# A change to a kernel

A Trainium2 kernel in Tile. Each change is traced through the code before it is run; then its result is given, and at the end why.

## The inputs

From the reference program:

~~~python
D_MODEL = 1024
BATCH = 1
SEQ = 512
DEPTH = 2
GRID_W = 64
CTX_LEN = 256
Q_BLOCK = 128
ROPE_BASE = 10000.0
LN_EPS = 1e-5
RMS_EPS = 1e-6
MLA_HEADS = 8
MLA_Q_RANK = 256
MLA_KV_RANK = 128
MLA_NOPE_DIM = 64
MLA_ROPE_DIM = 32
MLA_V_DIM = 64
MLA_SCALE = (MLA_NOPE_DIM + MLA_ROPE_DIM) ** -0.5
HG_HEADS = 4
HG_KEY_DIM = 128
HG_VAL_DIM = 128
HG_CHUNK = 64
HG_SCALE = HG_KEY_DIM ** -0.5
DIFF_HEADS = 4
DIFF_HEAD_DIM = 64
DIFF_V_DIM = 2 * DIFF_HEAD_DIM
DIFF_SCALE = DIFF_HEAD_DIM ** -0.5
BRANCH_WIDTH = 512
N_BRANCHES = 3
FF_HIDDEN = -(-8 * D_MODEL // (3 * 256)) * 256
DEEPNORM_ALPHA = (2 * DEPTH) ** 0.25
DEEPNORM_BETA = (8 * DEPTH) ** -0.25
IN_SPLITS = (
    MLA_Q_RANK, MLA_KV_RANK, MLA_ROPE_DIM,
    HG_HEADS * HG_KEY_DIM, HG_HEADS * HG_KEY_DIM,
    HG_HEADS * HG_KEY_DIM, HG_HEADS * HG_VAL_DIM,
    HG_HEADS * HG_VAL_DIM,
    DIFF_HEADS * 2 * DIFF_HEAD_DIM, DIFF_HEADS * 2 * DIFF_HEAD_DIM, DIFF_HEADS * DIFF_V_DIM,
)
~~~

The reference program's inputs, by name, type and shape:

~~~text
x: float32 [1, 512, 1024]
c: float32 [1, 1024]
ctx: float32 [1, 256, 1024]
c_ctx: float32 [1024]
w_mod: float32 [2, 1024, 6144]
b_mod: float32 [2, 6144]
w_in: float32 [2, 1024, 4512]
mla_q_norm: float32 [2, 256]
mla_kv_norm: float32 [2, 128]
w_uq: float32 [2, 256, 768]
w_ukv: float32 [2, 128, 1024]
hg_lb_logits: float32 [2, 2, 512]
hg_norm: float32 [2, 128]
diff_lambda: float32 [2, 4, 64]
diff_subln: float32 [2, 128]
w_branch: float32 [2, 3, 512, 1024]
w_gate: float32 [2, 3, 1024, 1024]
b_gate: float32 [2, 3, 1024]
w_o: float32 [2, 1024, 1024]
ln1_g: float32 [2, 1024]
ln1_b: float32 [2, 1024]
w_ff1: float32 [2, 1024, 5632]
w_ff2: float32 [2, 2816, 1024]
ln2_g: float32 [2, 1024]
ln2_b: float32 [2, 1024]
~~~

## The kernel

This version passes the check below. Parts that the changes do not touch are left out, as marked.

~~~python
import math
from contextlib import ExitStack
import numpy as np
import concourse.bass as bass
import concourse.tile as tile
from concourse import mybir
from concourse._compat import with_exitstack
F32 = mybir.dt.float32
F32R = mybir.dt.float32r
U8 = mybir.dt.uint8
AF = mybir.ActivationFunctionType
ALU = mybir.AluOpType
AX = mybir.AxisListType
P = 128
D = 1024
NK = 8
TX, TC, T = 512, 256, 768
XO = TC
DEPTH = 2
FF = 2816
NFF = FF // P
LN_EPS, RMS_EPS = 1e-5, 1e-6
ALPHA = (2 * DEPTH) ** 0.25
MLA_SCALE = 96 ** -0.5
DIFF_SCALE = 64 ** -0.5
HG_SCALE = 128 ** -0.5
NLEV = 7
LOADAHEAD = 3.0
MODJ = 2
O_HQ, O_FF, O_FB, O_HI, O_HG, O_DQ, O_DK, O_DV = 416, 928, 1440, 1952, 2464, 2976, 3488, 4000
GX, GC = (XO, TX), (0, TC)
XT = [2, 3, 4, 5]
CT = [0, 1]
def mmcost(n):
    return max(n, 250) * 0.000422
def rope_tables(rot):
    rows, gw = TX // 64, 64
    row, col = np.meshgrid(np.arange(rows, dtype=np.float32), np.arange(gw, dtype=np.float32), indexing="ij")
    nf = rot // 4
    inv = (np.float32(10000.0) ** (-np.arange(nf, dtype=np.float32) / np.float32(nf))).astype(np.float32)
    ang = np.concatenate([row.reshape(-1, 1) * inv, col.reshape(-1, 1) * inv], axis=-1).astype(np.float32)
    return np.cos(ang).astype(np.float32), np.sin(ang).astype(np.float32)
def const_arrays():
# ... lines 44 to 49 left out
        same = (i[:, None] // (2 * b)) == (i[None, :] // (2 * b))
# ... lines 51 to 53 left out
    c, s = rope_tables(64)
    rd = np.zeros((P, 2, TX), np.float32)
    for h in range(2):
        rd[64 * h:64 * h + 32, 0] = c.T
        rd[64 * h + 32:64 * h + 64, 0] = c.T
        rd[64 * h:64 * h + 32, 1] = -s.T
        rd[64 * h + 32:64 * h + 64, 1] = s.T
    out["k_rope_d"] = rd.reshape(P, 2 * TX)
    c, s = rope_tables(32)
    rm = np.zeros((P, TX), np.float32)
    rm[64:80] = c.T
    rm[80:96] = c.T
# ... lines 66 to 86 left out
    def __init__(self, clock, eng):
        self.clock, self.eng = clock, eng
    def __getattr__(self, op):
        def call(*a, **k):
            self.clock.note(self.eng, op, a, k)
            return getattr(getattr(self.clock.nc, self.eng), op)(*a, **k)
        return call
class Clock:
    def __init__(self, nc):
        self.nc = nc
        self.at = dict(tensor=0.0, vector=0.0, scalar=0.0, gpsimd=0.0, sync=0.0)
        self.busy = []
        self.wrote, self.used, self.prev, self.rings = {}, {}, {}, {}
        for e in ("tensor", "vector", "scalar", "gpsimd", "sync"):
            setattr(self, e, Port(self, e))
    def ring(self, key, bufs, tile):
        r = self.rings.setdefault(key, [])
        name = tile.tensor.name
        r.append(name)
        if len(r) > bufs:
            self.prev[name] = r[-bufs - 1]
        return tile
    @staticmethod
    def spans(ap):
        dims = [list(d) for d in ap.ap]
        pitch = dims[0][0]
        lo = ap.offset % pitch if pitch > 0 else ap.offset
        dims = sorted((d for d in dims[1:] if d[0] > 0 and d[1] > 1), reverse=True)
        outer = [0]
        if len(dims) > 1 and dims[0][1] <= 8:
            st, n = dims.pop(0)
            outer = [st * i for i in range(n)]
        ext = sum(st * (n - 1) for st, n in dims)
# ... lines 120 to 122 left out
    def over(self, log, ap, eng=None):
        t = 0.0
        ws = log.get(ap.tensor.name)
        if ws:
            for a, b in self.spans(ap):
                for x, y, e, g in ws:
                    if e > t and x <= b and a <= y and g != eng:
                        t = e
        return t
    def ready(self, *aps):
        return max(self.over(self.wrote, ap) for ap in aps)
    def freed(self, *aps):
        return max(self.over(self.used, ap) for ap in aps)
    def whole(self, name):
        return max([w[2] for w in self.used.get(name, ())], default=0.0)
    def next(self, key, bufs):
        r = self.rings.get(key, ())
        return self.whole(r[-bufs]) if len(r) >= bufs else 0.0
    def mark(self, log, ap, end, eng):
        ws = log.setdefault(ap.tensor.name, [])
        for a, b in self.spans(ap):
            ws[:] = [w for w in ws if not (a <= w[0] and w[1] <= b and w[2] <= end)]
            ws.append((a, b, end, eng))
    def transfer(self, t, c):
        for i, (a, b) in enumerate(self.busy):
            if a >= t + c:
                self.busy.insert(i, (t, t + c))
                break
            t = max(t, b)
        else:
            self.busy.append((t, t + c))
        self.busy = self.busy[-100:]
        return t + c
# ... lines 156 to 188 left out
    def __init__(self, t):
        self.t = t
class Need:
    def __init__(self, tok):
        self.tok = tok
class Job:
    def __init__(self, body, load=None, n=0, eng="vector", cost=0.0):
        self.body, self.load, self.n, self.eng, self.cost = body, load, n, eng, cost
        self.raw = self.hi = self.lo = None
        self.defer = self.late = False
        self.conv = None
        self.hold = False
class Kern:
    def __init__(self, ctx, tc, I, out):
        self.ctx, self.tc, self.I, self.out = ctx, tc, I, out
        self.nc = self.ck = Clock(tc.nc)
        self.cnt = 0
        self.done = set()
        ec = ctx.enter_context
        self.cp = ec(tc.tile_pool(name="const", bufs=1))
        self.wp = ec(tc.tile_pool(name="wp", bufs=2, reuse_waits="tile"))
        self.hp = ec(tc.tile_pool(name="hp", bufs=2, reuse_waits="tile"))
        self.sp = ec(tc.tile_pool(name="sp", bufs=22, reuse_waits="tile"))
        self.smp = ec(tc.tile_pool(name="smp", bufs=16, reuse_waits="tile"))
        self.pp = ec(tc.tile_pool(name="pp", bufs=2, space=bass.MemoryType.PSUM, reuse_waits="tile"))
        self.dp = ec(tc.tile_pool(name="dp", bufs=1, space=bass.MemoryType.DRAM))
        self.kp = self.fp = None
        self.kctx = self.fctx = None
        self.jobs, self.side, self.every, self.tick = [], [], 0, 0
        self.jpos = 0
        self.cur = None
        self.wjobs = []
        self.wload = self.wconv = 0
        self.rawout = [0, 0, 0]
        self.loflip = 0
        self.modq = []
        self.b1q = []
    def nm(self, s):
        self.cnt += 1
        return f"{s}{self.cnt}"
    def slab(self, dt=F32):
        return self.sp.tile([P, T], dt, tag="s", name=self.nm("s"))
    def k6(self, shape, dt=F32):
        return self.ck.ring("k", 8, self.kp.tile(shape, dt, tag="k", name=self.nm("k")))
    def sm(self, n):
        return self.smp.tile([P, n], F32, tag=f"sm{n}", bufs=12 if n <= 2 else 3, name=self.nm("sm"))
    def bank(self):
        return self.ck.ring("b", 4, self.pp.tile([P, 512], F32, tag="b", bufs=4, name=self.nm("b")))
    def sbank(self):
        return self.ck.ring("S", 2, self.pp.tile([P, 1024], F32, tag="S", bufs=2, name=self.nm("S")))
    def dram(self, shape):
        return self.dp.tile(shape, F32, name=self.nm("d"))
    def ln4(self):
        return self.fp.tile([P, D], F32, tag="ln", bufs=6, name=self.nm("ln"))
    def openF(self):
        self.fctx = ExitStack()
        self.fp = self.fctx.enter_context(self.tc.tile_pool(name=self.nm("F"), bufs=4, reuse_waits="tile"))
    def closeF(self):
        self.fctx.close()
        self.fp = None
    def openM(self):
        self.kctx = ExitStack()
        self.kp = self.kctx.enter_context(self.tc.tile_pool(name=self.nm("M"), bufs=8, reuse_waits="tile"))
    def closeM(self):
        self.kctx.close()
        self.kp = None
    def add(self, job):
        if self.side and job.load is not None and self.every:
            self.tick += 1
            while self.tick >= self.every and self.side:
                self.tick -= self.every
                j = self.side.pop(0)
                self._add(j)
                while self.side and self.side[0].load is None:
                    self._add(self.side.pop(0))
        self._add(job)
    def _add(self, job):
        self.jobs.append(job)
        if job.load is not None:
            job.widx = len(self.wjobs)
            self.wjobs.append(job)
    def flush_side(self):
        while self.side:
            self._add(self.side.pop(0))
    def pump(self, force=False):
        while self.wload < len(self.wjobs):
            j = self.wjobs[self.wload]
            if j.conv is not None and not j.hold:
                if self.rawout[2] == 2:
                    return
                pool, j.rk, tag, bufs = self.fp, 2, "ln", 6
            elif self.rawout[0] < 3:
                pool, j.rk, tag, bufs = self.wp, 0, "wr", 3
            elif j.late and self.fp is not None and self.rawout[1] < 1:
                pool, j.rk, tag, bufs = self.fp, 1, "wrf", 1
            else:
                return
# ... lines 286 to 288 left out
            j.raw = self.ck.ring(tag, bufs, pool.tile([P, D], F32, tag=tag, bufs=bufs, name=self.nm("wr")))
            j.load(j.raw)
            self.wload += 1
    def split_w(self, hi, lo, raw, eng=None):
        nc = self.nc
        nc.scalar.copy(hi, raw)
        (eng or nc.vector).tensor_tensor(lo, raw, hi.bitcast(F32), ALU.subtract)
    def do_conv(self, upto):
        self.pump()
        while self.wconv < min(upto, len(self.wjobs)):
            j = self.wjobs[self.wconv]
            if j.raw is None and (j.conv is None or j.hold):
                self.pump(True)
            if j.conv is not None:
                if j.raw is None:
                    return
                j.conv(j)
# ... lines 306 to 310 left out
            j.hi = self.ck.ring("wh", 3, self.wp.tile([P, D], F32R, tag="wh", bufs=3, name=self.nm("wh")))
            j.lo = self.ck.ring("wl", 3, self.wp.tile([P, D], F32R, tag="wl", bufs=3, name=self.nm("wl")))
# ... lines 313 to 316 left out
    def ahead(self, i, n):
        while n and i + 1 < len(self.wjobs):
            i += 1
            n -= self.wjobs[i].conv is None
        return i + 1
    def dstep(self):
        if self.cur is None:
            if self.jpos >= len(self.jobs):
                return None
            job = self.jobs[self.jpos]
            self.jpos += 1
            if job.load is not None:
                self.do_conv(self.ahead(job.widx, 1))
            self.cur = (job, job.body(job), [0], [None], self.jpos - 1)
            self.spent = 0.0
        job, gen, n, need, _ = self.cur
        if need[0] is not None:
            if need[0] not in self.done:
                return None
# ... lines 336 to 338 left out
        if self.modq and self.ck.ready(self.modq[0][0]()) <= self.ck.at["tensor"]:
            self.modq.pop(0)[1]()
        if job.load is not None and n[0] == 2 and not job.defer:
            self.do_conv(self.ahead(job.widx, 2))
        try:
# ... lines 344 to 354 left out
    def until(self, tok):
        while tok not in self.done:
            c = self.dstep()
            assert c is not None, (tok, self.cur and self.cur[3])
    def weave(self, lgen):
        owed = 0.0
        for r in lgen:
# ... lines 362 to 365 left out
            if isinstance(r, At):
                while self.ck.at["tensor"] < r.t - 0.1 and self.dstep() is not None:
                    pass
                continue
            owed += r
            while owed > 0.3:
                c = self.dstep()
                if c is None:
                    owed = 0.0
                    break
                owed -= c
    def drain(self):
        while self.jpos < len(self.jobs) or self.cur is not None:
            c = self.dstep()
            assert c is not None, self.cur[3]
    def split(self, hi, lo, src, lo_eng=None):
        nc = self.nc
        nc.scalar.copy(hi, src)
        (lo_eng or nc.vector).tensor_tensor(lo, src, hi.bitcast(F32), ALU.subtract)
    def mm3(self, out, lh, ll, rh, rl, first, last):
        nc = self.nc
        nc.tensor.matmul(out, lh, rh, start=first, stop=False)
        nc.tensor.matmul(out, lh, rl, start=False, stop=False)
        nc.tensor.matmul(out, ll, rh, start=False, stop=last)
    def fm_body(self, nk, rhs, groups, evac, m=P, wofs=0, needs=None):
        def body(job):
            hi = job.hi[:].rearrange("p (k n) -> p k n", k=NK)
            lo = job.lo[:].rearrange("p (k n) -> p k n", k=NK)
            yield from self.fm_groups(lambda k: (hi[:, wofs + k, :m], lo[:, wofs + k, :m]), nk, rhs, groups, evac, m, needs)
        return body
    def fm_groups(self, wt, nk, rhs, groups, evac, m=P, needs=None):
# ... lines 397 to 408 left out
    def hrhs(self, h):
        hi, lo = h
        return lambda k, o, n: (hi[:, k, o:o + n], lo[:, k, o:o + n])
    def load_fm(self, w, kt):
        def load(raw):
            n = w.shape[1]
            self.nc.sync.dma_start(
                raw[:].rearrange("p (k n) -> p k n", k=NK)[:, :kt, :n], w.rearrange("(k p) n -> p k n", p=P))
        return load
    def setup(self):
        nc, I, cp = self.nc, self.I, self.cp
        self.ident = cp.tile([P, P], F32, name="ident")
# ... lines 421 to 425 left out
        nc.tensor.transpose(ps[:, :16], rows[:16, :P], self.ident[:16, :16])
        sg = self.sm(16)
        nc.scalar.activation(sg[:], ps[:, :16], AF.Sigmoid)
        ca = self.cact = cp.tile([P, 16], F32, name="cact")
        nc.vector.tensor_mul(ca[:], ps[:, :16], sg[:])
        self.mc = [cp.tile([P, 4, NK, 2], F32, name=f"mc{l}") for l in range(DEPTH)]
        self.ab = {}
        self.c4 = cp.tile([P, NK, 4], F32R, name="c4")
# ... lines 434 to 437 left out
    def setup_rows(self):
        nc, I, cp = self.nc, self.I, self.cp
        dma = nc.gpsimd.dma_start
        self.vec = cp.tile([P, 8], F32, name="vec")
        dma(self.vec[:], I["k_vec"])
        self.sel = cp.tile([5, 2], F32, name="sel")
# ... lines 444 to 456 left out
    def setup_cols(self):
        nc, cp = self.nc, self.cp
        self.mhalf = cp.tile([P, 8], F32, name="mhalf")
        nc.vector.memset(self.mhalf[:], -0.5)
        cv = self.colv = cp.tile([P, 240], F32, name="colv")
# ... lines 462 to 471 left out
        self.e2 = cp.tile([P, 2, 2], F32R, name="e2")
        nc.scalar.copy(self.e2[:].rearrange("p a b -> p (a b)"), e2[:])
    def setup_late(self):
        nc, I, cp = self.nc, self.I, self.cp
        self.mask = cp.tile([P, NLEV, P], U8, name="mask")
        mv = self.mask[:].rearrange("p a b -> p (a b)")
# ... lines 478 to 481 left out
        self.rm = cp.tile([P, TX], F32, name="rm")
        nc.sync.dma_start(self.rm[:], I["k_rope_m"])
        self.rk = cp.tile([P, 4, 2, 32], F32, name="rk")
# ... lines 485 to 487 left out
        def t8(s):
            return cp.tile([P, 2, 4], F32, name=s)
# ... lines 490 to 504 left out
        for l in range(DEPTH):
# ... lines 506 to 514 left out
            nl = cp.tile([P, 1], F32, name=f"nlam{l}")
# ... lines 516 to 518 left out
            sg = cp.tile([P, 1], F32, name=f"subg{l}")
            nc.vector.tensor_scalar(sg[:], self.colv[:, 120 + l:121 + l], 1.0 - li, None, ALU.mult)
            self.subg.append(sg)
    def mod_block(self, l, blk, direct=False):
        nc, I = self.nc, self.I
        st = {}
# ... lines 525 to 548 left out
            def load(raw):
                nc.sync.dma_start(raw[:].rearrange("p (k n) -> p k n", k=2), w.rearrange("(k p) n -> p k n", p=P))
# ... lines 551 to 577 left out
    def mod_block_v(self, l, blk):
        nc, I = self.nc, self.I
        st = {}
        sec, half = blk // 2, blk % 2
        def fin():
            if sec in (2, 5):
                st["gs"] = gs = self.bc()
                nc.sync.dma_start(gs[:2, 512:], I["b_mod"][l:l + 1, blk * 512:(blk + 1) * 512].to_broadcast([2, 512]))
            hi, lo = (self.fp.tile([P, D], F32R, tag="ln", bufs=6, name=self.nm("ln")) for _ in range(2))
            acc = st["acc"]
            self.split(hi[:], lo[:], acc[:])
            st["hl"] = hi, lo
# ... lines 590 to 602 left out
        def post2():
            gs = st["gs"]
            p2 = self.bank()
            for q in range(4):
                nc.tensor.transpose(p2[:, q * 2:q * 2 + 2], gs[:2, q * P:(q + 1) * P], self.ident[:2, :2])
            si = {0: 0, 1: 1, 3: 2, 4: 3}[sec]
            dst = self.mc[l][:, si, half * 4:half * 4 + 4, :]
            nc.vector.tensor_tensor(dst, p2[:, :8].rearrange("p (q e) -> p q e", q=4),
                                    self.colv[:, l * 48 + blk * 4:l * 48 + blk * 4 + 4].unsqueeze(2).to_broadcast([P, 4, 2]), ALU.add)
            if si in (1, 3):
                nc.vector.tensor_scalar(dst, dst, 1.0, None, ALU.add)
            self.done.add(f"mod{l}_{blk}")
        def mk(u):
            w = I["w_mod"][l][u * 256:(u + 1) * 256, blk * 512:(blk + 1) * 512]
            def load(raw):
                nc.sync.dma_start(raw[:].rearrange("p (k n) -> p k n", k=2), w.rearrange("(k p) n -> p k n", p=P))
# ... lines 619 to 633 left out
            def body(job):
                yield 0.0
                if u == 3:
                    self.modq += [(lambda: st["acc"], fin), (lambda: st["hl"][1], post)]
                    if sec not in (2, 5):
                        self.modq.append((lambda: st["gs"], post2))
# ... lines 640 to 643 left out
    def mod_flush(self):
        def body(job):
            while self.modq:
                self.modq.pop(0)[1]()
                yield 0.4
            yield 0.1
        return [Job(body)]
    def affine(self, key, l, which, ln):
# ... lines 652 to 658 left out
        A, B = (self.cp.tile([P, NK, 2], F32, name=self.nm("ab")) for _ in range(2))
# ... lines 660 to 663 left out
    def mod_tile(self, key, t, xo, h):
        nc = self.nc
        hx = self.ln4()
        for g in range(2):
            yield from self.mod_half(key, t, xo, h, g, hx[:, g * 512:(g + 1) * 512], nc.scalar)
    def mod_half(self, key, t, xo, h, g, hx, eng):
        nc = self.nc
        cx = 0 if t in XT else 1
        A, B = self.ab[key]
# ... lines 673 to 690 left out
    def new_h(self):
        return [self.hp.tile([P, NK, T], F32R, tag="h", name=self.nm("h")) for _ in range(2)]
    def b1_load(self, l, u, dma):
        raw = self.bc()
        dma(raw[:, :832].rearrange("p (k n) -> p k n", k=2), self.I["w_in"][l][u * 256:(u + 1) * 256, 0:416].rearrange("(k p) n -> p k n", p=P))
        return raw
    def b1_conv(self, raw):
        for k in range(2):
            hi, lo = self.slab(F32R), self.slab(F32R)
            self.split_w(hi[:, :416], lo[:, :416], raw[:, k * 416:(k + 1) * 416])
            self.b1w.append((hi, lo))
# ... lines 702 to 709 left out
        sp = self.sbank()
# ... lines 711 to 725 left out
        rs = self.sm(2)
# ... lines 727 to 755 left out
    def b1_finish(self, l):
        yield At(max(self.ck.ready(self.b1q[0][3]), self.ck.next("b", 4)))
        self.b1_post()
        o = 0 if l == 0 else XO
        self.cqT = []
        for j in range(3):
            hi, lo = self.slab(F32R), self.slab(F32R)
            oo = o if j < 2 else 0
            self.split(hi[:, oo:], lo[:, oo:], self.cr[j][:, oo:])
            self.cqT.append((hi, lo))
        self.done.add(f"cq{l}")
        yield 1.0
    def uq_jobs(self, l):
        nc, I = self.nc, self.I
# ... lines 770 to 774 left out
            def load(raw, w=w):
                rv = raw[:].rearrange("p (k h n) -> p k h n", k=2, h=4)
                for k in range(2):
                    ww = w[k * P:(k + 1) * P].rearrange("p (h n) -> p h n", h=4)
                    nc.sync.dma_start(rv[:, k, :, 0:96], ww)
                    nc.sync.dma_start(rv[:, k, :, 96:112], ww[:, :, 80:96])
                    nc.sync.dma_start(rv[:, k, :, 112:128], ww[:, :, 64:80])
# ... lines 782 to 788 left out
                    def evac(ps, o, n):
                        if o == XO:
                            nc.scalar.activation(qs[0:64, o:o + n], ps[0:64, :n], AF.Identity, scale=MLA_SCALE)
                            nc.vector.tensor_tensor(qs[64:96, o:o + n], ps[64:96, :n], self.rm[64:96], ALU.mult)
                            tmp = self.slab()
                            nc.vector.tensor_tensor(tmp[64:96, :n], ps[96:128, :n], self.rm[96:128], ALU.mult)
                            nc.gpsimd.tensor_tensor(qs[64:96, o:o + n], qs[64:96, o:o + n], tmp[64:96, :n], ALU.add)
                        else:
                            nc.scalar.activation(qs[0:96, o:o + n], ps[0:96, :n], AF.Identity, scale=MLA_SCALE)
# ... lines 798 to 803 left out
        def load(raw):
            w = I["w_ukv"][l].rearrange("p (h a n) -> p a h n", h=8, a=2)
            rv = raw[:].rearrange("p (a h n) -> p a h n", a=2, h=8)
            for a in range(2):
                nc.sync.dma_start(rv[:, a], w[:, a])
# ... lines 809 to 813 left out
                def evac(ps, o, n):
                    if o == XO:
                        nc.scalar.copy(ks[:, o:o + n], ps[:, :n])
                    else:
                        nc.vector.tensor_copy(ks[:, o:o + n], ps[:, :n])
# ... lines 819 to 848 left out
            def body(job, nmj=nmj, j=j, groups=groups, park=park, ctxn=ctxn):
                s = self.slab()
                def evac(ps, o, n):
                    if o == XO:
                        nc.scalar.copy(s[:, o:o + n], ps[:, :n])
                    else:
                        nc.vector.tensor_copy(s[:, o:o + n], ps[:, :n])
                yield from self.fm_body(NK, self.hrhs(self.h), groups, evac, needs=[f"hx{l}", f"hc{l}"])(job)
                o = 0 if ctxn else XO
                nc.sync.dma_start(park[:, o:], s[:, o:])
                self.done.add(f"win{l}_{nmj}{j}")
            self.add(Job(body, self.load_fm(w, NK), 1024, "gpsimd", 24 * sum(mmcost(g[1]) for g in groups)))
    def mla(self, l):
# ... lines 862 to 866 left out
        tiles = []
# ... lines 868 to 871 left out
        st = {}
        self.ypark = {}
        yslab = {}
        SS = [self.sbank() for _ in range(2)]
        def prep_load(h):
            raw, rk = self.slab(), self.slab()
            o = 0 if l == 0 else XO
            nc.sync.dma_start(raw[:96, o:], self.qpark[h][:, o:])
            nc.sync.dma_start(rk[0:64], self.kpark[h // 2][(h % 2) * 64:(h % 2) * 64 + 64])
            st["raw", h] = raw, rk
        def prep(h):
            raw, rk = st.pop(("raw", h))
            o = 0 if l == 0 else XO
            q = self.k6([P, 2, T], F32R)
            self.split(q[:96, 0, o:], q[:96, 1, o:], raw[:96, o:])
            self.split(kt[h % 2][0:64, 0], kt[h % 2][0:64, 1], rk[0:64])
            st["q", h] = q
        def sA(i):
            h, t, nkc = tiles[i]
            q, k = st["q", h], kt[h % 2]
            S = SS[i % 2]
            ts = slice(t * P, (t + 1) * P)
            nkeys = nkc * P
            for a, b in ((0, min(512, nkeys)),) + (((512, nkeys),) if nkeys > 512 else ()):
                self.mm3(S[:, a:b], q[:96, 0, ts], q[:96, 1, ts], k[:96, 0, a:b], k[:96, 1, a:b], True, True)
        def sB(i):
            h, t, nkc = tiles[i]
            S = SS[i % 2]
            n = nkc * P
            mx, sm, pr = self.sm(1), self.sm(1), self.slab()
            nc.vector.reduce_max(mx[:], S[:, :n], AX.X, negate=True)
            nc.scalar.activation(pr[:, :n], S[:, :n], AF.Exp, bias=mx[:], accum_out=sm[:])
            st["E", i] = pr, sm
        def sB2(i):
            h, t, nkc = tiles[i]
            n = nkc * P
            pr, sm = st.pop(("E", i))
            rs = self.sm(1)
            nc.vector.reciprocal(rs[:], sm[:])
            nc.gpsimd.tensor_scalar(pr[:, :n], pr[:, :n], rs[:], 1.0, ALU.mult, ALU.mult)
            st["P", i] = pr
# ... lines 913 to 985 left out
        self.mv = None
        self.done.add(f"y{l}_0")
    def diff(self, l):
        nc, ck = self.nc, self.ck
        o0 = 0 if l == 0 else XO
        tiles = []
# ... lines 992 to 995 left out
        st = {}
        def prep_load(h):
            r = [self.slab() for _ in range(5)]
            for rr, rs, nmj, o in ((r[0], r[1], "dq", o0), (r[2], r[3], "dk", 0)):
                w = self.win[nmj, h]
                nc.sync.dma_start(rr[:, o:], w[:, o:])
                for a in range(0, P, 32):
                    nc.sync.dma_start(rs[a:a + 32, XO:], w[a ^ 32:(a ^ 32) + 32, XO:])
            nc.sync.dma_start(r[4][:], self.win["dv", h][:])
            st["raw", h] = r
# ... lines 1006 to 1035 left out
        def sA(i, mp):
            h, t, nkc = tiles[i]
            qab, kab, ql = st["qk", h]
            S = SS[mp]
            ts = slice(t * P, (t + 1) * P)
            nkeys = nkc * P
            r = slice(64 * mp, 64 * mp + 64)
            for a, b in ((0, min(512, nkeys)),) + (((512, nkeys),) if nkeys > 512 else ()):
                nc.tensor.matmul(S[:, a:b], qab[:, mp, ts], kab[:, mp, a:b], start=True, stop=False)
                nc.tensor.matmul(S[:, a:b], ql[r, ts], kab[r, mp, a:b], start=False, stop=True)
        def sB(i, mp):
            h, t, nkc = tiles[i]
            S = SS[mp]
            n = nkc * P
            mx, sm, pr = self.sm(1), self.sm(1), self.slab()
            nc.vector.reduce_max(mx[:], S[:, :n], AX.X, negate=True)
            nc.scalar.activation(pr[:, :n], S[:, :n], AF.Exp, bias=mx[:], accum_out=sm[:])
            st["E", i, mp] = pr, sm
        def sB3(i):
            h, t, nkc = tiles[i]
            n = nkc * P
            p1, s1 = st.pop(("E", i, 0))
            p2, s2 = st.pop(("E", i, 1))
            rho, r1 = self.sm(1), self.sm(1)
            nc.vector.reciprocal(rho[:], s2[:])
            nc.vector.scalar_tensor_tensor(rho[:], rho[:], self.nlam[l][:], s1[:], ALU.mult, ALU.mult)
            nc.vector.scalar_tensor_tensor(p1[:, :n], p2[:, :n], rho[:], p1[:, :n], ALU.mult, ALU.add)
            nc.vector.reciprocal(r1[:], s1[:])
            st["PD", i] = p1
            st["r1", i] = r1
# ... lines 1066 to 1116 left out
        SS = [self.sbank() for _ in range(2)]
# ... lines 1118 to 1122 left out
        for _ in prep_qk(0):
# ... lines 1124 to 1163 left out
    def vw(self, t, off, dims):
        a = t[:]
        return bass.AP(tensor=a.tensor, offset=a.offset + off, ap=[a.ap[0]] + dims)
    def hgrn(self, l):
# ... lines 1168 to 1170 left out
        st = {}
        def loads(h):
            r = {}
            for nmj in ("ff", "fb", "hq", "hi", "hg"):
                r[nmj] = self.slab()
                o = 0 if nmj in ("ff", "fb", "hi") else o0
                nc.sync.dma_start(r[nmj][:, o:], self.win[nmj, h][:, o:])
            st["raw", h] = r
        def gen(h):
            r = st.pop(("raw", h))
            KK, QQ, TT = self.k6([P, 2, T]), self.k6([P, 2, T]), self.k6([P, 2, T])
# ... lines 1182 to 1204 left out
                    nc.tensor.transpose(ps[:, j * P:(j + 1) * P], r["hi"][:, (gg + j) * P:(gg + j + 1) * P], self.ident[:])
                nc.scalar.copy(vt[:, gg * P:(gg + m) * P], ps[:, :m * P])
            yield At(max(ck.ready(sq[:, o0:], q[:, o0:]), ck.next("S", 2)))
            G = self.sbank()
# ... lines 1209 to 1218 left out
            def kcopy(lv):
                b = 1 << lv
                nbx = (T - o0) // (2 * b)
                kc = self.slab()
                nc.scalar.copy(kc[:, o0:].rearrange("p (a u i) -> p a u i", u=2, i=b),
                               self.vw(KK, o0, [[2 * b, nbx], [T + b, 2], [1, b]]))
                return kc
            kc = kcopy(0)
            for lv in range(NLEV):
# ... lines 1228 to 1232 left out
                G = self.sbank()
# ... lines 1234 to 1303 left out
            O = self.sbank()
# ... lines 1305 to 1313 left out
            o2 = self.slab()
            ss, rs = self.sm(6), self.sm(6)
            for c in range(ec, 6):
                cs = slice(c * P, (c + 1) * P)
                nc.scalar.activation(o2[:, cs], O[:, cs], AF.Square, accum_out=ss[:, c:c + 1])
            nc.vector.tensor_scalar(ss[:, ec:], ss[:, ec:], 1.0 / 128, RMS_EPS, ALU.mult, ALU.add)
            nc.gpsimd.tensor_tensor(rs[:, ec:], ss[:, ec:], self.mhalf[:, ec:6], ALU.pow)
            nc.vector.tensor_tensor(o2[:, o0:].rearrange("p (c n) -> p c n", c=ne), O[:, o0:T].rearrange("p (c n) -> p c n", c=ne),
                                    rs[:, ec:].unsqueeze(2).to_broadcast([P, ne, P]), ALU.mult)
            y = self.slab()
            for gg, m in (((0, 4), (4, 2)) if l == 0 else ((2, 4),)):
# ... lines 1325 to 1341 left out
    def merge_jobs(self, l, br, seq):
        nc, I = self.nc, self.I
        o0 = 0 if l == 0 else XO
        groups = [GX, GC] if l == 0 else [GX]
        st = {}
        gates, brans = [], []
        def yprep():
            st["y"] = []
            for j in range(4):
                raw = self.slab()
                nc.sync.dma_start(raw[:, o0:], self.ypark[br, j][:, o0:])
                yk = self.k6([P, 2, T], F32R)
                self.split(yk[:, 0, o0:], yk[:, 1, o0:], raw[:, o0:])
                st["y"].append(yk)
        def ytry():
            if "y" not in st and f"y{l}_{br}" in self.done and f"y{l}_2" in self.done:
                yprep()
        for o in range(8):
            def gate(job, o=o):
                sg = self.slab()
                st["sg", o] = sg
                ytry()
                def evac(ps, oo, n):
                    nc.scalar.activation(sg[:, oo:oo + n], ps[:, :n], AF.Sigmoid, bias=self.colv[:, 192 + l * 24 + br * 8 + o:193 + l * 24 + br * 8 + o])
                yield from self.fm_body(NK, self.hrhs(self.h), groups, evac)(job)
            jg = Job(gate, self.load_fm(I["w_gate"][l, br][:, o * P:(o + 1) * P], NK), 1024, "gpsimd", 24 * sum(mmcost(g[1]) for g in groups))
            gates.append(jg)
            def bran(job, o=o):
                sg = st.pop(("sg", o))
                if "y" not in st:
                    yield Need(f"y{l}_{br}")
# ... lines 1373 to 1377 left out
                def evac(ps, oo, n):
                    nc.vector.tensor_tensor(sg[:, oo:oo + n], sg[:, oo:oo + n], ps[:, :n], ALU.mult)
                    if seq > 0:
                        nc.gpsimd.tensor_tensor(sg[:, oo:oo + n], sg[:, oo:oo + n], mo[:, oo:oo + n], ALU.add)
                rhs = lambda k, oo, n: (st["y"][k][:, 0, oo:oo + n], st["y"][k][:, 1, oo:oo + n])
                yield from self.fm_body(4, rhs, groups, evac)(job)
                if seq < 2:
# ... lines 1385 to 1391 left out
                if o == 7:
                    st.clear()
                    self.done.add(f"m{l}_{seq}")
            brans.append(Job(bran, self.load_fm(I["w_branch"][l, br][:, o * P:(o + 1) * P], 4), 512, "gpsimd", 12 * sum(mmcost(g[1]) for g in groups)))
        lag = 8 if seq == 2 else 1
        for o in range(8 + lag):
            if o < 8:
                self.add(gates[o])
            if o >= lag:
                self.add(brans[o - lag])
    def sweep_jobs(self, key, w, nk, tiles, lhs, use_s, needs=(), keep=2):
        nc = self.nc
        acc, held = {}, []
        self.acc[key] = acc
        for k in range(nk):
            def load(raw, k=k):
                nc.sync.dma_start(raw[:], w[k * P:(k + 1) * P, :])
            def body(job, k=k):
                if k == 0:
                    for tok in needs:
                        yield Need(tok)
                    for ti, t in enumerate(tiles):
                        if use_s[ti]:
                            s = self.sbank()
                            acc[t] = (s[:, :512], s[:, 512:])
                        else:
                            acc[t] = (self.bank()[:], self.bank()[:])
                yield 0.0
                held.append((k, job, lhs(k)))
                if nk - keep <= k < nk - 1:
                    return
                for t in tiles:
                    ts = slice(t * P, (t + 1) * P)
                    for kk, jb, (lhi, llo) in held:
                        for hf in range(2):
                            ws = slice(hf * 512, hf * 512 + 512)
                            nc.tensor.matmul(acc[t][hf], lhi(ts), jb.hi[:, ws], start=(kk == 0), stop=False)
                            nc.tensor.matmul(acc[t][hf], lhi(ts), jb.lo[:, ws], start=False, stop=False)
                        for hf in range(2):
                            ws = slice(hf * 512, hf * 512 + 512)
                            nc.tensor.matmul(acc[t][hf], llo(ts), jb.hi[:, ws], start=False, stop=(kk == nk - 1))
                        yield 1.3
                    if k == nk - 1:
                        self.done.add(f"{key}_{t}")
                held.clear()
            jb = Job(body, load, 1024, "vector")
            jb.late = k >= 3
            jb.defer = k >= nk - keep + 1
            self.add(jb)
    def bc(self):
        return self.fp.tile([P, D], F32, tag="bc", bufs=3, name=self.nm("bc"))
    def bcast(self, src):
        t = self.bc()
        self.nc.sync.dma_start(t[:], src.to_broadcast([P, D]))
        return t
    def ln_evac(self, key, t, gb):
        x1 = self.ln4()
        a = self.acc[key].pop(t)
        for hf in range(2):
            hs = slice(hf * 512, hf * 512 + 512)
            self.nc.vector.tensor_tensor(x1[:, hs], gb[:, hs], a[hf], ALU.mult)
        return x1
    def ln_res(self, res):
        r = self.ln4()
        self.nc.sync.dma_start(r[:], res)
        return r
    def ln_front(self, x1, r):
        nc = self.nc
        nc.vector.scalar_tensor_tensor(x1[:], r[:], ALPHA, x1[:], ALU.mult, ALU.add)
        bs, mv = self.sm(12), self.sm(2)
        for hf in range(2):
            nc.vector.bn_stats(bs[:, hf * 6:hf * 6 + 6], x1[:, hf * 512:hf * 512 + 512])
        nc.vector.bn_aggr(mv[:], bs[:])
        v, rs = self.sm(1), self.sm(1)
        nc.vector.tensor_scalar(v[:], mv[:, 1:2], LN_EPS, None, ALU.add)
        nc.gpsimd.tensor_tensor(rs[:], v[:], self.mhalf[:, 0:1], ALU.pow)
        return mv, rs
    def ln_norm(self, x1, st):
        nc = self.nc
        mv, rs = st
        nc.vector.tensor_scalar(x1[:], x1[:], mv[:, 0:1], rs[:], ALU.subtract, ALU.mult)
    def ln_affine(self, x1, lng, lnb, out, eng):
        eng.tensor_tensor(x1[:], x1[:], lng[:], ALU.mult)
        eng.tensor_tensor(x1[:], x1[:], lnb[:], ALU.add)
        self.nc.sync.dma_start(out, x1[:])
    def ln_sweep(self, keys, gates, lng, lnb, res, out, akey, h, toks):
        tl = [t for _, ts in keys for t in ts]
        kt = {t: key for key, ts in keys for t in ts}
        g = self.bcast(gates[0])
        n, st, xs = len(tl), {}, {}
        rs = {i: self.ln_res(res(tl[i])) for i in range(2)}
        def norm(i):
            if i not in st:
                return
            yield At(self.ck.ready(st[i][1]))
            self.ln_norm(xs[i], st.pop(i))
            if akey is None:
                self.ln_affine(xs[i], lng, lnb, out(tl[i]), self.nc.gpsimd if i < n - 2 else self.nc.vector)
        def mod(i):
            if akey is None or i not in xs:
                return
            yield from self.mod_tile(akey, tl[i], xs[i], h)
            self.ln_affine(xs.pop(i), lng, lnb, out(tl[i]), self.nc.gpsimd)
            if tl[i] in toks:
                self.done.add(toks[tl[i]])
        for i in range(n + 2):
            if i < n:
                key = kt[tl[i]]
                if i and kt[tl[i - 1]] != key:
                    yield from norm(i - 1)
                    yield from mod(i - 2)
                    yield from mod(i - 1)
                yield Need(f"{key}_{tl[i]}")
                xs[i] = self.ln_evac(key, tl[i], g)
                self.done.add(f"ev_{key}_{tl[i]}")
                if i + 1 < n and kt[tl[i + 1]] != key:
                    g = self.bcast(gates[1])
                r = rs.pop(i)
                yield At(self.ck.ready(r, xs[i]))
                st[i] = self.ln_front(xs[i], r)
                if i + 2 < n:
                    rs[i + 2] = self.ln_res(res(tl[i + 2]))
            yield from norm(i - 1)
            yield from mod(i - 2)
    def ff1_jobs(self, l):
        nc, I = self.nc, self.I
        full = l == 0
        groups = [GX, GC] if full else [GX]
        first = groups if full else [(XO, 256), (XO + 256, 256)]
        needs = [f"h2x{l}", f"h2c{l}"] if full else [f"h2a{l}", f"h2x{l}"]
        self.act = [None] * NFF
        every, self.every = self.every, 0
        for j in range(NFF):
            if j == MODJ:
                self.every, self.tick = every, 0.0
            st = {}
            def gate(job, j=j, st=st):
                def evac(ps, o, n):
                    st["g", o] = self.fp.tile([P, TX], F32, tag="ac", bufs=4, name=self.nm("ac"))
                    nc.scalar.activation(st["g", o][:, :n], ps[:, :n], AF.Silu)
                if j == 0:
                    st["late"] = self.fm_body(NK, self.hrhs2, first[1:], evac, needs=needs[1:])(job)
                yield from self.fm_body(NK, self.hrhs2, groups if j else first[:1], evac, needs=None if j else needs)(job)
            def up(job, j=j, st=st):
                a = self.slab()
                self.act[j] = a
                def evac(ps, o, n):
                    nc.vector.tensor_tensor(a[:, o:o + n], st["g", o][:, :n], ps[:, :n], ALU.mult)
                if "late" in st:
                    job.defer = True
                    yield from self.fm_body(NK, self.hrhs2, first[:1], evac)(job)
                    yield from st["late"]
                    yield from self.fm_body(NK, self.hrhs2, first[1:], evac)(job)
                else:
                    yield from self.fm_body(NK, self.hrhs2, groups, evac)(job)
                if j == NFF - 1:
                    self.done.add(f"act{l}")
            w = I["w_ff1"][l]
            self.add(Job(gate, self.load_fm(w[:, j * P:(j + 1) * P], NK), 1024))
            self.add(Job(up, self.load_fm(w[:, FF + j * P:FF + (j + 1) * P], NK), 1024))
    def hrhs2(self, k, o, n):
        return self.h2[0][:, k, o:o + n], self.h2[1][:, k, o:o + n]
    def act_split(self, k, o, n):
        key = (o, n)
        def get(kk):
            d = self.actp.setdefault(key, {})
            if kk < NFF and kk not in d:
                hi = self.fp.tile([P, TX], F32R, tag="ac", bufs=4, name=self.nm("ac"))
                lo = self.fp.tile([P, TX], F32R, tag="ac", bufs=4, name=self.nm("ac"))
                self.split(hi[:, :n], lo[:, :n], self.act[kk][:, o:o + n], self.nc.vector)
                d[kk] = (hi, lo)
            return d.get(kk)
        r = get(k)
        get(k + 1)
        self.actp[key].pop(k)
        sh = lambda ts: slice(ts.start - o, ts.stop - o)
        return (lambda ts: r[0][:, sh(ts)]), (lambda ts: r[1][:, sh(ts)])
def build(ctx, tc, I, out):
    nc = tc.nc
    K = Kern(ctx, tc, I, out)
    K.acc, K.actp, K.mpark, K.m = {}, {}, {}, {}
    res = {}
    for t in range(6):
        res[t] = I["ctx"][0, t * P:(t + 1) * P] if t < 2 else I["x"][0, (t - 2) * P:(t - 1) * P]
    order = XT + CT
    def entry(l):
        K.b1w = []
        K.cr = [K.slab() for _ in range(4)]
        raws = [K.b1_load(l, u, nc.sync.dma_start) for u in range(3)]
        for u in range(4):
            K.b1_conv(raws[u])
            if u == 0:
                raws.append(K.b1_load(l, 3, nc.sync.dma_start))
    def start0(xin):
        K.b1w = []
        raws = [K.b1_load(0, u, K.nc.scalar.dma_start) for u in range(3)]
        for g in range(2):
            for blk in ((2, 0), (3, 1))[g]:
                yield Need(f"mod0_{blk}")
            for i, t in enumerate(XT):
                hx = K.fp.tile([P, TX], F32, tag="ac", bufs=4, name=K.nm("ac"))
                yield from K.mod_half("in0", t, xin[t], K.h, g, hx[:], (K.nc.scalar, K.nc.vector)[i % 2])
                if g == 1:
                    yield At(K.ck.ready(raws[0]))
                    K.b1_conv(raws.pop(0))
                    if i == 0:
                        raws.append(K.b1_load(0, 3, K.nc.sync.dma_start))
# ... lines 1599 to 1605 left out
        K.cr = [K.slab() for _ in range(4)]
        yield from K.b1_tile(0, XT[0])
        for i, t in enumerate(CT):
            yield from K.mod_tile("in0", t, xin[t], K.h)
            yield from K.b1_tile(0, XT[1 + i])
        K.done.add("hc0")
        for t in XT[3:] + CT:
            yield from K.b1_tile(0, t)
        K.b1w = None
# ... lines 1615 to 1617 left out
    with tc.manual_schedule():
# ... lines 1619 to 1625 left out
        K.h = K.new_h()
        K.win = {}
# ... lines 1628 to 1630 left out
        K.until("mod0_2")
        for t in XT:
            K.nc.scalar.dma_start(xin[t][:], res[t])
        K.weave(start0(xin))
        for l in range(DEPTH):
            full = l == 0
            K.closeF()
            K.openM()
# ... lines 1639 to 1644 left out
            e1 = len(K.jobs)
            K.merge_jobs(l, 0, 0)
            K.merge_jobs(l, 2, 1)
            e2 = len(K.jobs)
            K.merge_jobs(l, 1, 2)
            K.flush_side()
            ml = lambda k: ((lambda ts: K.m[k][0][:, ts]), (lambda ts: K.m[k][1][:, ts]))
            K.sweep_jobs(f"wx{l}", I["w_o"][l], NK, XT, ml, [1, 1, 0, 0])
            if full:
                K.sweep_jobs(f"wc{l}", I["w_o"][l], NK, CT, ml, [1, 1], [f"ev_wx{l}_{t}" for t in XT[:2]])
            K.flush_side()
            def lm(l=l):
                yield from K.mla(l)
                yield from K.diff(l)
                yield from K.hgrn(l)
            K.weave(lm())
            K.until(f"m{l}_2")
            K.closeM()
            K.openF()
            h2 = K.new_h()
            K.h2 = h2
            x1d = {t: K.dram([P, D]) for t in order}
            x2d = {t: K.dram([P, D]) for t in order}
            if full:
                K.side, K.every = sum([K.mod_block_v(1, b) for b in range(12)], []) + K.mod_flush(), 0.8
            K.ff1_jobs(l)
            K.flush_side()
            fx, fc = f"fx{l}", f"fc{l}"
            K.sweep_jobs(fx, I["w_ff2"][l], NFF, XT, lambda k: K.act_split(k, XO, TX), [1, 1, 0, 0], [f"h2c{l}"] if full else [])
            if full:
                K.sweep_jobs(fc, I["w_ff2"][l], NFF, CT, lambda k: K.act_split(k, 0, TC), [1, 1], [f"ev_{fx}_{t}" for t in XT[:2]])
                K.win1 = {}
                K.win = K.win1
                K.win_jobs(1, [d for d in ndiff if d[0] == "dq"])
                K.uq_jobs(1)
                K.win_jobs(1, [d for d in ndiff if d[0] != "dq"])
            def ln1(l=l):
                for b in range(6, 10):
                    yield Need(f"mod{l}_{b}")
                K.affine(f"mid{l}", l, 1, 128 + 8 * l)
                lng, lnb = K.bcast(I["ln1_g"][l:l + 1]), K.bcast(I["ln1_b"][l:l + 1])
                yield from K.ln_sweep([(f"wx{l}", XT)] + ([(f"wc{l}", CT)] if full else []), [K.grow[l][c:c + 1, 0] for c in range(2)],
                                      lng, lnb, lambda t: res[t], lambda t: x1d[t][:], f"mid{l}", h2,
                                      {XT[1]: f"h2a{l}", XT[3]: f"h2x{l}", CT[1]: f"h2c{l}"})
            def ln2(l=l):
                if full:
                    for b in range(4):
                        yield Need(f"mod1_{b}")
                    K.affine("in1", 1, 0, 160)
                yield Need(f"act{l}")
                if full:
                    yield Need("mod1_11")
                gr = [K.grow[l][c:c + 1, 1] for c in range(2)]
                lng, lnb = K.bcast(I["ln2_g"][l:l + 1]), K.bcast(I["ln2_b"][l:l + 1])
                if full:
                    K.h = hn = K.new_h()
                    yield from K.ln_sweep([(fx, XT)], gr, lng, lnb, lambda t: x1d[t][:], lambda t: x2d[t][:], "in1", hn, {})
                    gc = K.bcast(K.grow[l][1:2, 1])
                    K.done.add("hx1")
                    rc = [K.ln_res(x1d[t][:]) for t in CT]
                    xs = []
                    for t in CT:
                        yield Need(f"{fc}_{t}")
                        xs.append(K.ln_evac(fc, t, gc))
                    entry(1)
                    b1 = iter(XT)
                    yield from K.b1_tile(1, next(b1))
                    for i in range(2):
                        yield At(K.ck.ready(rc[i], xs[i]))
                        st = K.ln_front(xs[i], rc[i])
                        yield from K.b1_tile(1, next(b1))
                        yield At(K.ck.ready(st[1]))
                        K.ln_norm(xs[i], st)
                    yield from K.b1_tile(1, next(b1))
                    for i in range(2):
                        yield from K.mod_tile("in1", CT[i], xs[i], hn)
                    K.done.add("hc1")
                    for t in CT:
# ... lines 1723 to 1725 left out
                else:
                    yield from K.ln_sweep([(fx, XT)], gr, lng, lnb, lambda t: x1d[t][:], lambda t: out[0, (t - 2) * P:(t - 1) * P], None, None, {})
            K.weave(ln1())
            K.weave(ln2())
# ... lines 1730 to 1733 left out
def tile_hybrid_backbone(ctx, tc, out, ins):
    build(ctx, tc, ins, out)
_INS = ["x", "c", "ctx", "c_ctx", "w_mod", "b_mod", "w_in", "mla_q_norm", "mla_kv_norm", "w_uq", "w_ukv", "hg_lb_logits",
        "hg_norm", "diff_lambda", "diff_subln", "w_branch", "w_gate", "b_gate", "w_o", "ln1_g", "ln1_b", "w_ff1", "w_ff2",
        "ln2_g", "ln2_b"]
def kernel(**inputs):
    import concourse.bacc as _bacc
    from concourse.bass_utils import run_bass_kernel_spmd as _run
    nc = _bacc.Bacc("TRN2", target_bir_lowering=False, num_devices=1)
    arrays, aps = {}, {}
    src = {n: np.ascontiguousarray(inputs[n]) for n in _INS}
    src.update(const_arrays())
    for name, a in src.items():
        arrays[f"in_{name}_dram"] = a
        aps[name] = nc.dram_tensor(f"in_{name}_dram", a.shape, mybir.dt.from_np(a.dtype), kind="ExternalInput").ap()
    out = nc.dram_tensor("out_0_dram", (1, TX, D), F32, kind="ExternalOutput").ap()
# ... lines 1750 to 1754 left out
~~~

## The check

Each version is built for the chip and then run in the instruction-level simulator with its race detector on. The run must end, and the outputs must be finite and agree with the reference within bounds. A version can fail by a data race, a semaphore race, a deadlock, NaN or inf, wrong values, a read of memory that it has not written, or a refusal by the build. The simulator fills memory that was never written with NaN and refuses most reads of bytes that still belong to an earlier tile. Tile gives a tile its slot at its first write; tiles of one tag take their slots in the order in which the code first writes them, while other ready work may be reordered; a deadlock over slots is found when the kernel is built.

## Change 1, to the kernel above

~~~diff
--- before.py
+++ after.py
@@ -1484,9 +1484,15 @@
             if i not in st:
                 return
             yield At(self.ck.ready(st[i][1]))
-            self.ln_norm(xs[i], st.pop(i))
-            if akey is None:
-                self.ln_affine(xs[i], lng, lnb, out(tl[i]), self.nc.gpsimd if i < n - 2 else self.nc.vector)
+            if akey is not None:
+                self.ln_norm(xs[i], st.pop(i))
+                return
+            mv, rs = st.pop(i)
+            nb = self.sm(1)
+            self.nc.gpsimd.tensor_tensor(nb[:], mv[:, 0:1], rs[:], ALU.mult)
+            self.nc.gpsimd.tensor_scalar(nb[:], nb[:], -1.0, 1.0, ALU.mult, ALU.mult)
+            self.nc.scalar.activation(xs[i][:], xs[i][:], AF.Identity, scale=rs[:], bias=nb[:])
+            self.ln_affine(xs[i], lng, lnb, out(tl[i]), self.nc.gpsimd if i < n - 1 else self.nc.vector)
         def mod(i):
             if akey is None or i not in xs:
                 return
@@ -1556,8 +1562,10 @@
         def get(kk):
             d = self.actp.setdefault(key, {})
             if kk < NFF and kk not in d:
-                hi = self.fp.tile([P, TX], F32R, tag="ac", bufs=4, name=self.nm("ac"))
-                lo = self.fp.tile([P, TX], F32R, tag="ac", bufs=4, name=self.nm("ac"))
+                if kk == NFF - 1:
+                    hi, lo = self.slab(F32R), self.slab(F32R)
+                else:
+                    hi, lo = (self.fp.tile([P, TX], F32R, tag="ac", bufs=4, name=self.nm("ac")) for _ in range(2))
                 self.split(hi[:, :n], lo[:, :n], self.act[kk][:, o:o + n], self.nc.vector)
                 d[kk] = (hi, lo)
             return d.get(kk)
@@ -1670,7 +1678,7 @@
             K.ff1_jobs(l)
             K.flush_side()
             fx, fc = f"fx{l}", f"fc{l}"
-            K.sweep_jobs(fx, I["w_ff2"][l], NFF, XT, lambda k: K.act_split(k, XO, TX), [1, 1, 0, 0], [f"h2c{l}"] if full else [])
+            K.sweep_jobs(fx, I["w_ff2"][l], NFF, XT, lambda k: K.act_split(k, XO, TX), [1, 1, 0, 0], [f"h2c{l}"] if full else [], 2)
             if full:
                 K.sweep_jobs(fc, I["w_ff2"][l], NFF, CT, lambda k: K.act_split(k, 0, TC), [1, 1], [f"ev_{fx}_{t}" for t in XT[:2]])
                 K.win1 = {}
~~~

### Trace

**Step 1. The diff, in order.**
- Hunk 1, `norm` in `ln_sweep`: with `akey` set, still `ln_norm`. With `akey` None, GpSimd makes `nb` (a new `sm(1)`, tag `sm1`) and ScalarE normalises `xs[i]` in place. The `ln_affine` engine test moves from `n - 2` to `n - 1`.
- Hunk 2, `act_split.get`: for `kk == NFF - 1` (21) `hi` and `lo` come from `self.slab(F32R)` (pool `sp`, tag `s`, 22 slots of [128, 768]) instead of pool `fp`, tag `ac`, 4 slots.
- Hunk 3, the `fx` sweep: passes `keep` as a literal 2.

**Step 2. Hunk 3.** `def sweep_jobs(..., needs=(), keep=2)` has `needs` seventh and `keep` eighth, so the literal 2 lands on `keep` and equals the default. Nothing moves.

**Step 3. Hunk 1, algebra and operands.** `ln_norm` computed (x - mean) * rs. The new form is x * rs + nb with nb = -(mean * rs), which is the same value apart from rounding. `mv` comes from `bn_aggr` on VectorE into an `sm(2)` tile, and `rs` from the GpSimd `pow`; `ln_front` writes both before `norm` pops them. All are SBUF [128, 1] fp32 operands, so GpSimd touches no PSUM. The Trainium skill, on ScalarE's activations, says scale and bias may each be a per-partition pointer operand. Is `nb` read before it lands? Tile tracks the write/read chain GpSimd to GpSimd to ScalarE and emits the semaphores. This closes.

**Step 4. Hunk 1, slots and loop.** `sm1` has 12 slots. Each trip uses `v`, `rs` and now `nb`: three tiles, with `rs` living until the following trip's `norm`. At most a handful are live, and none is held across the sweep. With n = 4: i = 0 runs norm(-1), which returns because -1 is not in `st`; i = 1 runs norm(0); i = 4 runs norm(3), which alone goes to VectorE; i = 5 runs norm(4), which returns. `xs[i]` stays in its `ln` tile, written in place in order. Only layer 1's `ln2` passes None. This closes.

**Step 5. Hunk 2, shapes.** A slab is 768 columns wide. The split writes `[:, :n]` with n = 512 for `(XO, TX)` or 256 for `(0, TC)`. The lambdas read `sh(ts)`, offsets 0 to n, so every byte read was written. The dtype stays F32R. No new space is reserved, because tag `s` exists already with the same 3072 bytes per partition. Only the supply of slots is open.

**Step 6. Who holds tag `s` during the sweep?** In `ff1_jobs`, each `up` does `a = self.slab()` and `self.act[j] = a` for j = 0..21. That is 22 tiles in a pool opened with `bufs=22`. By the end of ff1 all 22 slots hold `act` tiles. A slot is released when every accessor of its tile has finished, and the new slab's first write waits for that.

**Step 7. When does `act[0]` have its last reader? Layer 1 first.** There only `fx` runs, with key `(256, 512)`. `get(0)` and `get(1)` read `act[0]` and `act[1]` at the start of the sweep, so by k = 20, when `get(k + 1)` asks for kk = 21, slots 0 and 1 have long been free. Layer 1 is fine.

**Step 8. Layer 0.** Here `full` is true and two sweeps are queued: `fx` with `K.act_split(k, XO, TX)`, and after it `fc` with `K.act_split(k, 0, TC)`. The groups are `[GX, GC]`, so each `act[j]` carries the context columns 0..255 too. `fc` reads `self.act[kk][:, 0:256]` for every kk from 0 to 21. Hence no `act` tile has had its last read while `fx` runs; all 22 slots stay owned.

First trip of `fx`, k = 0: get(0) and get(1) fill 4 `ac` slots. Middle trip, k = 10: get(11) reuses the `ac` slots of kk = 9 after its matmuls. Neither touches tag `s`. At k = 20, `get(21)` takes two slabs, the 23rd and 24th live tiles of a 22-slot tag. `nc.scalar.copy(hi, src)` is the first write of `hi`; it must wait for an `act` tile's release, which includes the `fc` read of that tile.

**Step 9. Could the `fc` reads come first?** In emission order, no: `dstep` finishes one job before starting the next, and `fc`'s k = 0 body begins with `yield Need(f"ev_{fx}_{t}")`, tokens set after `ln_evac` of the `fx` accumulators. Those accumulators need kk = 21, because `start=(kk == 0)` to `stop=(kk == nk - 1)` spans it.

Could ready work be reordered so that `fc`'s splits run early? `fc` get(0) and get(1) need four `ac` slots, which kk = 19 and kk = 20 of `fx` hold last. With `keep` 2, `nk - keep <= k < nk - 1` holds at k = 20, so kk = 20 is held and issued with kk = 21, tile by tile: for t = 2 both, then t = 3. The kk = 20 slots are released only after its matmuls for t = 5, which stand on TensorE behind kk = 21's matmuls for t = 2. The skill's TensorE page says matmuls start and complete in program order. So, with each engine's instructions kept in written order by `tc.manual_schedule()`, releasing `act[1]` (read by `fc` get(1)) needs kk = 20's slots, which need kk = 21's matmuls, which need both new slabs.

**Step 10. Another source of free slots?** Could some other `s` tile end and leave two slots? With 22 `act` tiles live in 22 slots there is no other tile in the tag. The slabs that `entry(1)` takes come after `Need(f"{fc}_{t}")`, and `win_jobs` and `uq_jobs` are queued after `fc`; they are later claimants, not suppliers. The parts of `dstep` and `ln2` left out do not alter which tiles `fc` reads.

**Step 11. Weighing.** Hunks 1 and 3 close. Hunk 2 asks for two slabs in layer 0 while all 22 are owned by `act` tiles whose context columns are still to be read by `fc`, which itself waits on the `fx` result. The cycle is: slab write, release of `act`, `fc` split, `fx` accumulation, slab write. It depends on no timing, and a slot deadlock of this kind is found when the kernel is built. The forecast is a deadlock.

Verdict before the run: it deadlocks (chance of passing: 4 in 100).

### Result

The version deadlocked.

~~~text
DeadlockException: Deadlock detected!
Tile s2591_14548 (needed by I-14550, InstTensorCopy from kernel.py::92) is waiting for a slot of tag 's' of pool 'sp' (bufs=22); all of that tag's slots are held by s2065_10612, s2091_10828, s2105_10961, s2125_11110, s2142_11256, s2165_11418, s2182_11555, s2202_11714, s2224_11870, s2242_12015, s2260_12161, s2281_12312, s2296_12452, s2319_12614, s2336_12751, s2356_12909, s2376_13060, s2394_13205, s2413_13356, s2435_13509, s2449_13647, s2467_13781.
If the tiles on a line above must be live at the same time, raise bufs= for their tag or give some of them another tag.
  line 1758, in kernel: with tile.TileContext(nc) as tc:
~~~

## Trying a fix

Steps 6, 8 and 9 found it: `s2591_14548`, the `hi` slab of `get(21)` in the layer 0 `fx` sweep, waits on tag `s` (bufs=22), whose 22 listed holders are the `act` tiles that `fc` still reads. The repair can withhold slabs from that sweep alone; `fc` and layer 1 free slots beforehand.

~~~diff
--- before.py
+++ after.py
@@ -1558,10 +1558,10 @@
     def hrhs2(self, k, o, n):
         return self.h2[0][:, k, o:o + n], self.h2[1][:, k, o:o + n]
-    def act_split(self, k, o, n):
+    def act_split(self, k, o, n, final=True):
         key = (o, n)
         def get(kk):
             d = self.actp.setdefault(key, {})
             if kk < NFF and kk not in d:
-                if kk == NFF - 1:
+                if final and kk == NFF - 1:
                     hi, lo = self.slab(F32R), self.slab(F32R)
                 else:
@@ -1679,5 +1679,5 @@
             K.flush_side()
             fx, fc = f"fx{l}", f"fc{l}"
-            K.sweep_jobs(fx, I["w_ff2"][l], NFF, XT, lambda k: K.act_split(k, XO, TX), [1, 1, 0, 0], [f"h2c{l}"] if full else [], 2)
+            K.sweep_jobs(fx, I["w_ff2"][l], NFF, XT, lambda k, final=not full: K.act_split(k, XO, TX, final), [1, 1, 0, 0], [f"h2c{l}"] if full else [], 2)
             if full:
                 K.sweep_jobs(fc, I["w_ff2"][l], NFF, CT, lambda k: K.act_split(k, 0, TC), [1, 1], [f"ev_{fx}_{t}" for t in XT[:2]])
~~~

Layer 0 `fx` returns to four `ac` slots, as in the passing kernel. `fc` and layer 1 `fx` are the last readers of `act`, so at k = 20 their splits of kk 0 to 20 have been emitted and slots of tag `s` can free without kk = 21. No space is added. The remaining risks are a slot order between the `fc` slabs and later layer 1 slabs, and the ScalarE normalisation, whose values have not yet been simulated. Both look small. Chance of passing: 91 in 100.

The patched version passed the check.

The pass confirms that withholding the slabs from layer 0's `fx` cures the fault. It also ran the slabs in `fc` and in layer 1, and hunk 1's ScalarE normalisation, though no run tested either alone. The patched version was not run on a chip. It gives up the change's separate slots for kk = 21 in that one sweep.

## Why change 1 failed

A tile keeps its slot until its last accessor has finished, and the first write of a new tile of that tag waits for a free slot. With all 22 slots held by `act` tiles, the extra pair of slabs is therefore safe only in a sweep that is the last reader of `act`. Before the change these lines were protected by taking tag `ac` for every kk.

On a chip. The build stops while the instructions are being ordered, so no program exists and nothing reaches a chip.

The trace in hindsight. The forecast before the run of the change was right. Steps 6, 8 and 9 decided it, and they hold. Step 9's doubt, whether `fc` splits could run early, is settled for this build: the message shows no slot free for the waiting tile, although by that step's own account kk = 19's `ac` slots could have served `get(0)`. Step 10's last sentence leans on left-out parts of `dstep` and `ln2`, but the printed `act_split` and the `fc` call fix what `fc` reads. The message names neither the layer nor what the holders are; both are read from the code, and the pass of the patched version, which takes slabs away from layer 0's `fx` alone, bears the reading out.

To carry over. When a change moves a temporary into a tag that long-lived tiles already fill, count the slots separately for each layer or path, and find the last reader of each holder, including a later sweep that itself waits on the temporary.
